# A change to a kernel

A Trainium2 kernel in raw Bass. Each change is traced through the code before it is run; then its result is given, and at the end why.

## The inputs

From the reference program:

~~~python
D_MODEL = 1024
BATCH = 1
SEQ = 256
DEPTH = 2
EPS = 1e-6
GLA_HEADS = 4
GLA_DK = 128
GLA_DV = 256
GLA_GATE_RANK = 16
GLA_GATE_TAU = 16.0
GLA_CHUNK = 64
GLA_PROJ = GLA_HEADS * (2 * GLA_DK + 2 * GLA_DV) + GLA_GATE_RANK
SWA_HEADS = 16
SWA_KV_HEADS = 4
SWA_GROUP = SWA_HEADS // SWA_KV_HEADS
SWA_HEAD_DIM = 64
SWA_WINDOW = 128
SWA_BLOCK = 128
ROT_DIM = SWA_HEAD_DIM // 4
ROPE_THETA = 500000.0
PEER_HEADS = 8
PEER_N_KEYS = 128
PEER_EXPERTS = PEER_N_KEYS * PEER_N_KEYS
PEER_TOPK = 16
PEER_QDIM = 256
PEER_BLOCK = 128
CHUNK = 64
Q_BLOCK = 128
D_FF = 4 * D_MODEL
A_HEADS = 4
A_DQK = 128
A_DV = D_MODEL // A_HEADS
B_HEADS = 8
B_NOPE = 128
B_ROPE = 64
B_VDIM = D_MODEL // B_HEADS
B_QLORA = 384
B_KVLORA = 256
ROPE_THETA_2 = 10000.0
N_A = DEPTH // 2
N_B = DEPTH - N_A
A_PROJ = A_HEADS * (2 * A_DQK + A_DV) + D_MODEL + 2 * A_HEADS
_drawn_inputs = setup_inputs
def setup_inputs(seed=0):
    out = dict(first_inputs(seed))
    for name, value in second_inputs(seed + 1).items():
        if name != "x":
            out[name + "_2"] = value
    return out
def setup_inputs(seed=0):
    import zlib
    import numpy as np
    out = dict(_drawn_inputs(seed))
    spreads = {}
    factors = {'norm_g': 3.314,
     'gla_b_g2': 4.359,
     'gla_norm_g': 7.062,
     'kv_mod_b': 6.407,
     'kv_norm_g': 8.0,
     'swa_sinks': 8.0,
     'mod_b_2': 2.682,
     'norm_g_2': 3.094,
     'a_head_norm_2': 8.0,
     'b_q_norm_2': 8.0,
     'kv_mod_b_2': 8.0,
     'kv_norm_2': 8.0,
     'kv_lora_norm_2': 8.0}
    for name, (base, spread) in spreads.items():
        noise = np.random.default_rng([zlib.crc32(name.encode()), seed]).standard_normal(out[name].shape)
        drawn = base * np.exp(spread * noise) if base else spread * noise
        out[name] = __import__('jax').numpy.asarray(drawn.astype(out[name].dtype))
    for name, factor in factors.items():
        out[name] = (out[name] * factor).astype(out[name].dtype)
    return out
~~~

## The kernel

This version passes the check below. Parts that the changes do not touch are left out, as marked.

~~~python
from contextlib import ExitStack
import numpy as np
import concourse.bass as bass
from concourse import mybir
from concourse.alu_op_type import AluOpType as ALU
ACT = mybir.ActivationFunctionType
AX = mybir.AxisListType.X
F32 = mybir.dt.float32
I32 = mybir.dt.int32
U32 = mybir.dt.uint32
F32R = mybir.dt.float32r
BF16 = mybir.dt.bfloat16
P = 128
D = 1024
DC = D // P
# ... lines 16 to 26 left out
PEER_H, KEYS, TOPK = 8, 128, 16
N_EXP = KEYS * KEYS
# ... lines 29 to 59 left out
LOOP_STRIPS = 6
# ... lines 61 to 91 left out
def build(nc, io, marks):
    new_marks = {}
    with ExitStack() as ctx:
        def sb(name, shape, dt=F32):
            return ctx.enter_context(nc.sbuf_tensor(name, shape, dt))
        def sem(name):
            return ctx.enter_context(nc.semaphore(name))
# ... lines 99 to 114 left out
        gate = sb("gate", [P, KEYS * SEQ])
# ... lines 116 to 119 left out
        subk = sb("subk", [P, 2, 2, KEYS])
# ... lines 121 to 130 left out
        after = sb("after", [P, 2 * P])
# ... lines 132 to 153 left out
                self.buf, self.at = buf, at
            def take(self, *shape):
                n = int(np.prod(shape))
                ap = self.buf[:, self.at:self.at + n]
                self.at += n
                if len(shape) == 2:
                    return ap.rearrange("p (a b) -> p a b", a=shape[0])
                if len(shape) == 3:
                    return ap.rearrange("p (a b c) -> p a b c", a=shape[0], b=shape[1])
                if len(shape) == 4:
                    return ap.rearrange("p (a b c d) -> p a b c d", a=shape[0], b=shape[1], c=shape[2])
                return ap
        def bc(ap, *shape):
            return ap.to_broadcast([P, *shape])
        common = Area(gate)
        xn = common.take(NT, D)
        row = common.take(D)
        diag = common.take(8, P)
        yT = common.take(DC, SEQ)
        LAYER = common.at
        assert (LAYER, LAYER - DC * SEQ) == (LAYER_AT, Y_AT)
        fin_row = yT.rearrange("p a b -> p (a b)")[:, 0:D]
        kept = gate[:, LAYER:LAYER + NT * D].rearrange("p (a b) -> p a b", a=NT)
        vector_steps, scalar_steps, tensor_steps, gpsimd_steps = (
            sem("vector_steps"), sem("scalar_steps"), sem("tensor_steps"), sem("gpsimd_steps"))
        slab_landed = [[sem(f"slab_landed{j}_{e}") for e in range(2)] for j in range(RING)]
        slab_used = sem("slab_used")
        hi_made, lo_made = sem("hi_made"), sem("lo_made")
        gate_lo_made = sem("gate_lo_made")
        hi_free, lo_free = sem("hi_free"), sem("lo_free")
        banks_free = sem("routes_banks_free")
        x_kept, x_back = sem("x_kept"), sem("x_back")
        sems = {"V": vector_steps, "A": scalar_steps, "T": tensor_steps, "G": gpsimd_steps, "S": slab_used, "L": lo_free}
        cols_landed, inputs_landed = sem("cols_landed"), sem("inputs_landed")
        gla_in_landed = sem("gla_inputs_landed")
        head_norm_landed = sem("head_norm_landed")
        first_mod_landed = [[sem(f"first_mod_landed_{q}{k}") for k in range(DC)] for q in ("scalar", "gpsimd")]
        first_mod_used = sem("first_mod_used")
        mod_landed = [sem("mod_landed0"), sem("mod_landed1")]
        mod_used = sem("mod_used")
        strip_added = sem("strip_added")
        strip_summed = sem("strip_summed")
        strip_stored = sem("strip_stored")
        u_drained, u_copied, u_added = sem("u_drained"), sem("u_copied"), sem("u_added")
        hot_rows, hot_cols = sem("hot_rows"), sem("hot_cols")
        hot_equal = sem("hot_equal")
        mlp_drained, mlp_squared, hid_made = sem("mlp_drained"), sem("mlp_squared"), sem("hid_made")
        routes_full = sem("routes_full")
        out_written = sem("out_written")
        class Steps:
            def __init__(self, eng, key):
                self.eng, self.key, self.n, self.seen = eng, key, 0, {}
            def step(self, mark=None):
                self.n += 1
                if mark:
                    new_marks[mark] = (self.key, self.n)
                return 1
            def wait_ge(self, semaphore, value):
                if self.seen.get(id(semaphore), 0) < value:
                    self.seen[id(semaphore)] = value
                    self.eng.wait_ge(semaphore, value)
        def when(mark):
            key, value = marks.get(mark, ("V", 1))
            return sems[key], value
        def slab_done(s, mark=None):
            if mark:
                new_marks[mark] = ("S", PLAIN[s])
            return 1
        def ps_reg(bank, col, n):
            return ps[:, bank, col:col + n]
        G0 = Area(gate, LAYER)
        gla_wgl = G0.take(DC, 16)
        gla_wg2 = G0.take(512)
        gla_ng = G0.take(DV)
        first_mod = G0.take(DC, D)
        first_acc = [gate[:, n * D:(n + 1) * D] for n in (2, 3, 2, 3)]
        ang = G0.take(NT, 40)
        angq = G0.take(NT, 40)
        GLA_AT = G0.at
        def load_inputs_sync(sp):
            sp.dma_start(cols[:, :], io["cols"]).then_inc(cols_landed, 16)
            sp.dma_start(x[:, :, :], io["x"]).then_inc(inputs_landed, 16)
            sp.dma_start(rows[:, :], io["rows"][0, 0:N_ROWS_KEPT].partition_broadcast(P)).then_inc(inputs_landed, 16)
            sp.dma_start(pos_i[:, :], io["pos"]).then_inc(inputs_landed, 16)
            sp.dma_start(subk[:, :, :, :], io["subk"]).then_inc(inputs_landed, 16)
            sp.dma_start(w_gates[:, :, :], io["w_gates"]).then_inc(inputs_landed, 16)
            sp.dma_start(gla_wgl, io["w_gl"]).then_inc(inputs_landed, 16)
            sp.dma_start(gla_wg2[0:16], io["w_g2"]).then_inc(inputs_landed, 16)
            sp.dma_start(gla_ng, io["rows"][0, ROWS["gla_norm"]:ROWS["gla_norm"] + DV].partition_broadcast(P)).then_inc(inputs_landed, 16)
        ALL_INPUTS = 8 * 16
        def col(name, i=0):
            return cols[:, COLS[name] + 8 * i:COLS[name] + 8 * i + 8]
# ... lines 246 to 249 left out
                    if s:
                        eng.wait_ge(first_mod_used, (s - 1) * DC + k + 1)
                    eng.dma_start(first_mod[:, k, :], io["mod"][s * DC + k]).then_inc(first_mod_landed[s >= 2][k], 16)
        def first_mod_vector(v, strips):
            v.wait_ge(*when("c_act"))
            for s in strips:
                for k in range(DC):
                    first_chunk_vector(v, s, k)
        def first_chunk_vector(v, s, k):
            acc = first_acc[s]
            v.eng.wait_ge(first_mod_landed[s >= 2][k], 16 * (s + 1 - 2 * (s >= 2)))
            w = first_mod[:, k, :]
            if k == 0:
                if s in (2, 3):
                    v.wait_ge(*when(f"first_strip{s - 2}.sum"))
                ins = nc.vector.tensor_scalar(acc, w, c_act[:, 0:1], None, ALU.mult)
            else:
                v.eng.wait_ge(first_mod_used, s * DC + k)
                ins = nc.vector.scalar_tensor_tensor(out=acc, in0=w, scalar=c_act[:, k:k + 1], in1=acc,
                                                     op0=ALU.mult, op1=ALU.add)
            ins.then_inc(first_mod_used, 1)
        def first_chunks_vector(v, first, last):
            for n in range(first, last):
                first_chunk_vector(v, 2 + n // DC, n % DC)
        def first_mod_store(v, strips, bank):
            v.wait_ge(*when(f"first_strip{strips[-1]}.sum"))
            for n, s in enumerate(strips):
                nc.vector.tensor_tensor(modc[:, s, :], ps_reg(bank, 8 * n, 8),
                                        cols[:, COLS["mod_b"] + 8 * s:COLS["mod_b"] + 8 * s + 8], ALU.add) \
                    .then_inc(vector_steps, v.step(f"first_strip{s}"))
        def strip_sum_tensor(acc, bank, at=0):
            for j in range(8):
                last = nc.tensor.matmul(ps[:, bank, at + j:at + j + 1], acc[:, j * P:(j + 1) * P], ones[:, 0:1],
                                        start=True, stop=True)
            return last
        def first_mod_tensor(t, strips, bank):
            for mark in free[bank]:
                t.wait_ge(*when(mark))
            for n, s in enumerate(strips):
                t.eng.wait_ge(first_mod_used, (s + 1) * DC)
                strip_sum_tensor(first_acc[s], bank, 8 * n) \
                    .then_inc(tensor_steps, t.step(f"first_strip{s}.sum"))
            free[bank] = [f"first_strip{strips[-1]}"]
        def strip_loads_gpsimd(pool, l):
# ... lines 294 to 308 stand in the diff
            if k == 0:
                ins = nc.vector.tensor_scalar(mod_acc, mod_slots[0], c_act[:, c0:c0 + 1], None, ALU.mult)
            else:
                v.eng.wait_ge(mod_used, q + (before + k))
                ins = nc.vector.scalar_tensor_tensor(out=mod_acc, in0=mod_slots[k % 2],
                                                     scalar=c_act[:, c0 + k:c0 + k + 1], in1=mod_acc,
                                                     op0=ALU.mult, op1=ALU.add)
            ins.then_inc(mod_used, 1)
        def strip_store_vector(v, l, n):
            v.eng.wait_ge(strip_summed, n + (l * LOOP_STRIPS + 1))
            s = n + V_FIRST[l]
            nc.vector.tensor_tensor(
                modc[:, bass.ds(s, 1), :].rearrange("p a n -> p (a n)"), ps_reg(7, 0, 8),
                cols[:, bass.ds(s * 8 + COLS["mod_b"], 8)], ALU.add).then_inc(strip_stored, 1)
        side_landed = [sem(f"side_landed{n}") for n in range(4)]
        side_slots = [small[:, n * D:(n + 1) * D] for n in range(4)]
        def side_acc(s):
            for strips in SIDE_STRIPS.values():
                if s in strips:
                    at_ = KEYS * SEQ - (len(strips) - strips.index(s)) * D
                    return gate[:, at_:at_ + D]
        def side_loads_gpsimd(g, stage):
            for s in SIDE_STRIPS[stage]:
                for k in range(DC):
                    n = SIDE.index(s) * DC + k
                    if n >= 4:
                        g.wait_ge(*when(f"side{n - 4}"))
                    g.eng.dma_start(side_slots[n % 4], io["mod"][PLACE[s] * DC + k]).then_inc(side_landed[n % 4], 16)
        def side_chunks_vector(v, stage, first, last):
            for q in range(first, last):
                s, k = SIDE_STRIPS[stage][q // DC], q % DC
                n = SIDE.index(s) * DC + k
                c = k + (0 if s < MOD2[0] else 8)
                acc = side_acc(s)
                v.eng.wait_ge(side_landed[n % 4], 16 * (n // 4 + 1))
                if k == 0:
                    ins = nc.vector.tensor_scalar(acc, side_slots[n % 4], c_act[:, c:c + 1], None, ALU.mult)
                else:
                    v.wait_ge(vector_steps, v.n)
                    ins = nc.vector.scalar_tensor_tensor(out=acc, in0=side_slots[n % 4], scalar=c_act[:, c:c + 1],
                                                         in1=acc, op0=ALU.mult, op1=ALU.add)
                ins.then_inc(vector_steps, v.step(f"side{n}"))
        def side_sums_tensor(t, stage, bank, first=0, last=None):
            for mark in free[bank]:
                t.wait_ge(*when(mark))
            for m, s in enumerate(SIDE_STRIPS[stage][first:last]):
# ... lines 355 to 357 left out
        def side_stores_vector(v, stage, bank, first=0, last=None):
            strips = SIDE_STRIPS[stage][first:last]
# ... lines 360 to 365 left out
        def row_from_col(v_or_t, name, source, bank, who):
            if who == "V":
                v = v_or_t
                v.wait_ge(vector_steps, v.n)
                nc.vector.tensor_tensor(diag, ident[:, :].unsqueeze(1).to_broadcast([P, 8, P]),
                                        source.unsqueeze(2).to_broadcast([P, 8, P]), ALU.mult) \
# ... lines 372 to 397 left out
        def stats_scalar(a, name, after, src=None, n=D, parts=NT):
# ... lines 399 to 483 left out
        def turned_vector(v, name, dst, mul=None, add=None, bank=0, chunks=DC, out=None):
            for c in range(chunks):
# ... lines 486 to 489 left out
                elif add is None:
# ... lines 491 to 500 left out
        def gemm_T(t, name, weights, blocks, chunks, src, ready, bank=0, nbanks=4):
            per = min(blocks, 4 if chunks == 3 else SLAB // (chunks * P))
            for b in range(blocks):
# ... lines 504 to 517 left out
                elif b % 2:
# ... lines 519 to 559 left out
        def tile_gemm_M(t, name, weights, slabs, hi, lo, hi_mark, lo_mark, banks, width=D, last_by_tile=False):
# ... lines 561 to 585 left out
            if last_by_tile:
                for kind in (((split_hi, hi), (split_lo, hi)), ((split_hi, lo),)):
                    for b in range(2):
                        for w, src in kind:
# ... lines 590 to 595 left out
                            elif src is lo:
# ... lines 597 to 656 left out
        def splits_scalar(a, name, first, last):
            for b in range(first, last):
# ... lines 659 to 671 left out
        def less_splits_vector(v, name, first, last):
            for b in range(first, last):
# ... lines 674 to 894 left out
        assert S1.at <= KEYS * SEQ
# ... lines 896 to 1051 left out
        def gla_vector(v):
# ... lines 1053 to 1090 left out
            nc.vector.tensor_tensor(restart.rearrange("p (n c) -> p n c", c=CHUNK),
                                    b4[:, :, CHUNK - 1:CHUNK].to_broadcast([P, H_GLA * NCH, CHUNK]), b4,
# ... lines 1093 to 1123 left out
            for i in range(NT):
# ... lines 1125 to 1128 left out
                nc.vector.copy_predicated(st, gmask_f.bitcast(U32).unsqueeze(1).to_broadcast([P, H_GLA, P]),
# ... lines 1130 to 1151 left out
            nc.vector.tensor_tensor(og.rearrange("p a (h e) -> p (a h) e", e=DV),
                                    og.rearrange("p a (h e) -> p (a h) e", e=DV),
                                    gla_ng.unsqueeze(1).to_broadcast([P, NT * H_GLA, DV]), ALU.mult) \
                .then_inc(vector_steps, v.step())
            less_splits_vector(v, "gla_out", 0, 2)
            row_from_col(v, "g1_0", modc[:, PLACE[MOD1[0] + G1], :], 0, "V")
            for i in range(NT):
                heads_var_vector(v, "gla.r", i)
                v.wait_ge(*when(f"gla.oc{i}0"))
                v.wait_ge(*when(f"gla.oc{i}1"))
                heads_gated_vector(v, "gla.r", i, o_, og, "gla.gated")
            row_store(v, "g1_0", 0)
            turned_lo_vector(v, "gla.on", yT_lo, gla_y, bank=4)
            first_chunks_vector(v, 16, 18)
            for n in range(18, 24):
                less_splits_vector(v, "gla_out", n - 16, n - 15)
                first_chunks_vector(v, n, n + 1)
            v.wait_ge(vector_steps, v.n)
            tile_residual_vector(v, "gla_out", "n2_0", 1)
        SCORES = 112 * SEQ
        scores = gate[:, SCORES:].rearrange("p (t g n) -> p t g n", t=NT, g=2 * PEER_H)
        peer_qT = gate[:, 80 * SEQ:(80 + 2 * PEER_H) * SEQ].rearrange("p (g n) -> p g n", g=2 * PEER_H)
        A = Area(small)
        e_sel = A.take(3, NT, HK)
        top_v = A.take(2 * PEER_H, TOPK)
        top_if = A.take(2 * PEER_H, TOPK)
        top_i = A.take(2 * PEER_H * TOPK).bitcast(U32).rearrange("p (a b) -> p a b", b=TOPK)
        cand = A.take(TOPK * TOPK)
        cand2 = A.take(TOPK * TOPK)
        c_i = A.take(HK).bitcast(U32)
        c_part = A.take(HK).bitcast(U32)
        c_pf = A.take(HK)
        match = A.take(4, TOPK, TOPK)
        s_left = cand2[:, 0:KEYS]
        assert A.at <= 4224
        B = Area(small)
        HALF = KEYS // 2
        GROUP = 8
        W_PARTS = 3
        def take_bf16(*shape):
            n = int(np.prod(shape))
            ap = B.take(n // 2).bitcast(BF16)
            return ap.rearrange("p (a b) -> p a b", a=shape[0]) if len(shape) == 2 else ap
        PAIR = 2
        selT = take_bf16(2 + W_PARTS, SEQ * PAIR).rearrange("p n (t q) -> p n t q", q=PAIR)
        keys_bf = take_bf16(1, KEYS)[:, 0, :]
        hot_c = [take_bf16(GROUP, KEYS) for _ in range(2)]
        hot_r = [[take_bf16(GROUP, HALF) for _ in range(W_PARTS)] for _ in range(2)]
        w_left = B.take(SEQ)
        assert B.at <= 4224
        def split_gemm_T(t, name, weights, blocks, hi, lo, nbanks=4, source=None):
            for b in range(blocks):
                tile = TILE0[weights] + b
                bk = (b // 2) % nbanks
                out = ps[:, bk, (b % 2) * SEQ:(b % 2 + 1) * SEQ]
                if b % 2 == 0:
                    for mark in free[bk]:
                        t.wait_ge(*when(mark))
                t.eng.wait_ge(hi_made, tile + 1)
                tile = TILE0[weights] + b
                def passes(w, part, src, chunks=range(DC)):
                    for c in chunks:
                        t.wait_ge(*when(f"{source or name}.{part}{c}"))
                        ins = nc.tensor.matmul(out, w[:, b % 2, c * P:(c + 1) * P], src[:, c, :],
                                               start=(c == 0 and w is split_hi and src is hi),
                                               stop=(c == DC - 1 and w is split_lo))
                        if b and c == 0 and w is split_lo:
                            ins.then_inc(hi_free, 1)
                    return ins
                passes(split_hi, "hi", hi)
                if b:
                    passes(split_hi, "lo", lo)
                t.eng.wait_ge(lo_made, tile + 1)
                if b:
                    passes(split_lo, "hi", hi).then_inc(lo_free, 1)
                else:
                    passes(split_lo, "hi", hi, range(DC - 1))
                    passes(split_hi, "lo", lo).then_inc(hi_free, 1)
                    passes(split_lo, "hi", hi, range(DC - 1, DC)).then_inc(lo_free, 1)
                if b % 2:
                    new_marks[f"{name}.full{b // 2}"] = ("L", 2 + tile + 1)
                    free[bk] = [f"{name}.out{b // 2}"]
        def peer_score_tensor(t, l):
            split_gemm_T(t, f"pq{l}", f"peer_q{l}", 2 * PEER_H, hT_hi, hT_lo)
            for i in range(NT):
                for g in range(2 * PEER_H):
                    bk = 4 + (4 * i + g // 4) % 4
                    if g % 4 == 0:
                        for mark in free[bk]:
                            t.wait_ge(*when(mark))
                        t.wait_ge(*when(f"pq{l}.out{min(7, 2 * (g // 4) + 1)}"))
                    ins = nc.tensor.matmul(ps[:, bk, (g % 4) * KEYS:(g % 4 + 1) * KEYS], peer_qT[:, g, i * P:(i + 1) * P],
                                           subk[:, l, g % 2, :], start=True, stop=True)
                    if g % 4 == 3:
                        ins.then_inc(tensor_steps, t.step(f"sc{l}.full{i}{g // 4}"))
# ... lines 1247 to 1268 left out
            with t.eng.Fori(0, 3) as i:
# ... lines 1270 to 1292 left out
            def routed(i):
                for j in range(8):
                    routes_group_tensor(t, i * 8 + (2 * l * GROUPS + j - GROUPS), j % 2)
# ... lines 1296 to 1301 left out
            with t.eng.Fori(4, 8) as i:
                routed(i)
            t.seen.clear()
        def strip_sum(t, chunks_used):
            t.eng.wait_ge(mod_used, chunks_used)
# ... lines 1307 to 1317 left out
        def split_lo_gpsimd(g, name, i0, i1):
            g.eng.wait_ge(lo_made, i0 * 8 + TILE0[name])
            with g.eng.Fori(i0, i1) as i:
# ... lines 1321 to 1338 left out
        def peer_score_scalar(a, l):
# ... lines 1340 to 1375 left out
            def late_step(i, first):
                for j in range(8):
                    for e in range(2):
                        split_hi_scalar(a, f"u{l}", i, j, e, 8)
                    if j == 0 and first:
                        drain(i - 1, 7)
                        continue
                    if j >= 2 or not first:
                        late_gelu(i if j >= 2 else i - 1, (j - 2) % 8)
                    late_copy(i if j else i - 1, (j - 1) % 8)
            def step(i, first=False):
                for j in range(8):
                    for e in range(2):
                        if j or not first:
# ... lines 1390 to 1392 left out
                    elif not first:
                        drain(i - 1, 7)
                    if j == 4 and isinstance(i, int) and i == 3:
# ... lines 1396 to 1399 left out
            with a.eng.Fori(1, 3) as i:
# ... lines 1401 to 1404 left out
            with a.eng.Fori(5, 8) as i:
# ... lines 1406 to 1419 left out
        def peer_choose_vector(v, l):
# ... lines 1421 to 1437 left out
            for i in range(NT):
# ... lines 1439 to 1444 left out
                for h in range(PEER_H):
                    v.wait_ge(vector_steps, v.n)
                    nc.vector.tensor_tensor(
                        cand.rearrange("p (a b) -> p a b", a=TOPK),
                        top_v[:, 2 * h, :].unsqueeze(2).to_broadcast([P, TOPK, TOPK]),
                        top_v[:, 2 * h + 1, :].unsqueeze(1).to_broadcast([P, TOPK, TOPK]), ALU.add) \
# ... lines 1451 to 1454 left out
                for part, (op, n) in enumerate(((ALU.logical_shift_right, 4), (ALU.bitwise_and, 15))):
# ... lines 1456 to 1459 left out
                    for hh in range(2):
                        cut = slice(hh * 64, hh * 64 + 64)
                        ranks = match.rearrange("p a b c -> p (a b) c")
                        nc.vector.tensor_tensor(
                            ranks, c_pf[:, cut].unsqueeze(2).to_broadcast([P, 4 * TOPK, TOPK]),
                            iota[:, 0:TOPK].unsqueeze(1).to_broadcast([P, 4 * TOPK, TOPK]), ALU.is_equal) \
# ... lines 1466 to 1468 left out
                        nc.vector.tensor_tensor(
                            match, match, ids.unsqueeze(2).to_broadcast([P, 4, TOPK, TOPK]), ALU.mult) \
# ... lines 1471 to 1477 left out
            nc.vector.tensor_copy(big.unsqueeze(2), w[:, :, 0:1]).then_inc(vector_steps, v.step())
            v.wait_ge(vector_steps, v.n)
            nc.vector.tensor_tensor(w, w, big.unsqueeze(2).to_broadcast([P, NT * PEER_H, TOPK]), ALU.subtract) \
                .then_inc(vector_steps, v.step(f"chosen{l}"))
            v.wait_ge(*when(f"weights{l}.exp"))
            nc.vector.tensor_reduce(big, w, AX, ALU.add).then_inc(vector_steps, v.step())
            v.wait_ge(vector_steps, v.n)
            nc.vector.reciprocal(stat[:, 16:32], big).then_inc(vector_steps, v.step())
            v.wait_ge(vector_steps, v.n)
            nc.vector.tensor_tensor(w, w, stat[:, 16:32].unsqueeze(2).to_broadcast([P, NT * PEER_H, TOPK]), ALU.mult) \
                .then_inc(vector_steps, v.step(f"weights{l}"))
            for i in range(NT):
                v.wait_ge(*when(f"sel{l}.turned{i}"))
                if i == 0:
                    v.wait_ge(*when(f"sel{l}.turned1"))
                for n in range(2):
                    nc.vector.tensor_copy(selT[:, n, i * P:(i + 1) * P, :],
                                          ps[:, 4 + i, n * P:(n + 1) * P].unsqueeze(2).to_broadcast([P, P, PAIR])) \
                        .then_inc(vector_steps, v.step(f"selT{l}"))
                nc.vector.tensor_copy(w_left[:, i * P:(i + 1) * P], ps[:, 4 + i, 2 * P:3 * P]) \
                    .then_inc(vector_steps, v.step(f"selT{l}"))
            if l == 0:
                first_mod_store(v, (5,), 6)
            nc.vector.tensor_copy(keys_bf, iota[:, :]).then_inc(vector_steps, v.step())
            v.wait_ge(vector_steps, v.n)
            for n in range(W_PARTS):
                nc.vector.tensor_copy(selT[:, 2 + n, :, :], w_left.unsqueeze(2).to_broadcast([P, SEQ, PAIR])) \
                    .then_inc(vector_steps, v.step())
                v.wait_ge(vector_steps, v.n)
                if n < W_PARTS - 1:
                    nc.vector.tensor_tensor(w_left, w_left, selT[:, 2 + n, :, 0], ALU.subtract) \
                        .then_inc(vector_steps, v.step())
                    v.wait_ge(vector_steps, v.n)
        def peer_turn_tensor(t, l):
            t.wait_ge(*when(f"weights{l}"))
            for i in range(NT):
                for mark in free[4 + i]:
                    t.wait_ge(*when(mark))
                for part in range(3):
                    ins = nc.tensor.transpose(ps[:, 4 + i, part * P:(part + 1) * P], e_sel[:, part, i, :], ident[:, :])
                ins.then_inc(tensor_steps, t.step(f"sel{l}.turned{i}"))
        GROUPS = SEQ // 8
        def at(ap2d, i, step, off, n):
# ... lines 1521 to 1549 stand in the diff
            gv = gate[:, :].rearrange("p (n t) -> p n t", t=SEQ)[:, (p % 2) * HALF:(p % 2 + 1) * HALF, :]
            if isinstance(i, int):
                dst = gv[:, :, 64 * i + 8 * j:64 * i + 8 * j + 8]
            else:
                dst = gv[:, :, bass.ds(i * 64 + 8 * j, 8)]
            nc.vector.tensor_tensor(dst, dst, ps[:, 5 + j % 2, :].rearrange("p (t n) -> p n t", t=8),
                                    ALU.mult).then_inc(banks_free, 1)
        STRIP_CHUNKS = [[0], [1], [2], [3, 4], [5], [6], [7], []]
        def routed_slab_vector(v, name, l, i, j, first, with_strip=False):
            odd = name[0] == "v"
            p = 2 * l + odd
            routes_group_vector(v, p, i, j, first)
            if first and j == 0 and not odd:
                v.eng.wait_ge(lo_made, TILE0[name] + TILES // 2)
            for e in range(2):
                split_lo_vector(v, name, i, j + (0 if odd else 32), e)
            if first and j == 1:
                v.eng.wait_ge(u_drained, (l + 1) * 68 if odd else l * 68 + 4 + 32)
            if not odd and not (first and j == 0):
                u_sum_vector(v, l, i if j else i - 1, (j - 1) % 8)
            if j:
                routes_merge_vector(v, p, i, j - 1)
            elif not first:
                routes_merge_vector(v, p, i - 1, 7)
            if odd and with_strip:
                strip_part_vector(v, l, i, j)
        def u_sum_vector(v, l, i, j):
            v.eng.wait_ge(u_copied, i * 8 + (l * 32 + j + 1))
            u = u_part[:, :, :]
            bank = 2 * (j % 2)
            nc.vector.tensor_tensor(u, u, ps[:, bank:bank + 2, SEQ:2 * SEQ], ALU.add).then_inc(u_added, 1)
        def strip_part_vector(v, l, i, j):
            for k in STRIP_CHUNKS[j]:
                strip_chunk_vector(v, l, i * DC - 2 * DC, k, 8 * l)
            if j == 7:
                strip_store_vector(v, l, i - 2)
        def peer_routes_vector(v, l):
            for name in (f"u{l}", f"v{l}"):
                for j in range(8):
                    routed_slab_vector(v, name, l, 0, j, True)
                for i0, i1 in ((1, 2), (2, 4)):
                    with v.eng.Fori(i0, i1) as i:
                        for j in range(8):
                            routed_slab_vector(v, name, l, i, j, False, i0 == 2)
                if name[0] == "u":
                    u_sum_vector(v, l, 3, 7)
                routes_merge_vector(v, 2 * l + (name[0] == "v"), 3, 7)
            v.eng.wait_ge(lo_free, TILE0[f"v{l}"] + 2 + LAYER // SEQ)
            row_from_col(v, f"g2_{l}", modc[:, PLACE[MOD1[l] + G2], :], 5, "V")
            def slab(i, j):
                for e in range(2):
                    split_lo_vector(v, f"v{l}", i, j, e)
                strip_part_vector(v, l, i, j)
            with v.eng.Fori(4, 7) as i:
                for j in range(8):
                    slab(i, j)
            for j in range(8):
                slab(7, j)
                if j == 1:
                    v.seen.clear()
                    row_store(v, f"g2_{l}", 5)
                if l and j == 2:
                    row_from_col(v, "fin", col("fin"), 5, "V")
                if l and j == 5:
                    row_store(v, "fin", 5, fin_row)
            v.seen.clear()
        def routes_group_tensor(t, n_group, r):
            t.eng.wait_ge(hot_rows, n_group + 1)
            t.eng.wait_ge(hot_cols, n_group + 1)
            t.eng.wait_ge(banks_free, n_group + 1)
            for n in range(8):
                for m in range(W_PARTS):
                    ins = nc.tensor.matmul(ps[:, 5 + r % 2, n * HALF:(n + 1) * HALF], hot_c[r % 2][:, n, :],
                                           hot_r[r % 2][m][:, n, :], start=(m == 0), stop=(m == W_PARTS - 1))
            ins.then_inc(routes_full, 1)
        def peer_out_tensor(t, l):
            t.eng.wait_ge(u_added, (l + 1) * 32 + 2)
            for b in range(4):
                for n in range(4):
                    nc.tensor.matmul(ps[:, b, n * P:(n + 1) * P], zeros[:, :], zeros[:, :], start=(n == 0), stop=True,
                                     skip_group_check=True)
            first_tile = TILE0[f"v{l}"]
            before = LOOP_STRIPS * DC * l
            def body(i, routes, strip):
                for j in range(8):
                    if routes:
                        routes_group_tensor(t, i * 8 + ((2 * l + 1) * GROUPS + j), j % 2)
                    if l and isinstance(i, int) and (i, j) == (7, 4):
                        row_from_col(t, "fin", None, 5, "T")
                    if j == 7 and strip:
                        strip_sum(t, i * DC + (before - DC))
                    if isinstance(i, int) and i == j == 7:
                        last_slab()
                        continue
                    for e in range(2):
                        tile = first_tile + 2 * j + e
                        t.eng.wait_ge(hi_made, i * 16 + (tile + 1))
                        for w, g in ((split_hi, gate_hi), (split_hi, gate_lo), (split_lo, gate_hi)):
                            if g is gate_lo:
                                t.eng.wait_ge(gate_lo_made, i * 16 + (TILES * l + 2 * j + e + 1))
                            if w is split_lo:
                                t.eng.wait_ge(lo_made, i * 16 + (tile + 1))
                            for n in range(NT):
                                for nb in range(2):
                                    ins = product(e, w, g, n, nb)
                                    if n == 0 and nb == 0 and w is split_lo:
                                        ins.then_inc(hi_free, 1)
                        ins.then_inc(lo_free, 1)
            def product(e, w, g, n, nb):
                return nc.tensor.matmul(ps[:, 2 * nb + n, :], g[:, e, n * P:(n + 1) * P],
                                        w[:, e, nb * BANK:(nb + 1) * BANK],
                                        start=False, stop=True, skip_group_check=True)
            def last_slab():
                kinds = ((split_hi, gate_hi), (split_hi, gate_lo), (split_lo, gate_hi))
                for e in range(2):
                    tile = first_tile + TILES - 2 + e
                    t.eng.wait_ge(hi_made, tile + 1)
                    t.eng.wait_ge(gate_lo_made, TILES * (l + 1) - 1 + e)
                    for w, g in kinds:
                        if w is split_lo:
                            t.eng.wait_ge(lo_made, tile + 1)
                        for nb in range(2):
                            ins = product(e, w, g, 0, nb)
                            if e and w is split_lo:
                                ins.then_inc(tensor_steps, t.step(f"peer{l}.res.full{2 * nb}"))
                for nb in range(2):
                    for e in range(2):
                        for w, g in kinds:
                            ins = product(e, w, g, 1, nb)
                            if nb and g is gate_lo:
                                ins.then_inc(hi_free, 1)
                        if nb:
                            ins.then_inc(lo_free, 1)
# ... lines 1683 to 1685 left out
            for i0, i1, routes, strip in ((1, 2, True, False), (2, 4, True, True), (4, 7, False, True)):
                with t.eng.Fori(i0, i1) as i:
# ... lines 1688 to 1693 left out
            t.eng.wait_ge(strip_stored, (l + 1) * LOOP_STRIPS)
            for b in range(4):
                free[b] = [f"peer{l}.res.out{b}"]
        def peer_out_scalar(a, l):
# ... lines 1698 to 1700 left out
            for half in range(2):
                a.eng.wait_ge(banks_free, (2 * l + 1 + half) * GROUPS + 2)
                with a.eng.Fori(4 * half, 4 * half + 4) as i:
# ... lines 1704 to 1707 left out
        def peer_out_vector(v, l):
            v.eng.wait_ge(strip_stored, (l + 1) * LOOP_STRIPS)
# ... lines 1710 to 1718 left out
        def rope_vector(v, buf, i, half, off, tmp):
            heads = buf.shape[1]
            x1, x2 = buf[:, :, 0:half], buf[:, :, half:2 * half]
            s, c = (trig[:, n, i, off:off + half].unsqueeze(1).to_broadcast([P, heads, half]) for n in range(2))
# ... lines 1723 to 1758 left out
        def scores_tensor(t, at_, products, ready):
            for mark in ready:
                t.wait_ge(*when(mark))
            for i in range(NT):
                for g in range(at_.groups[i]):
# ... lines 1764 to 1766 left out
                    pairs = [products(at_.per[i] * g + hh, i, kt) for hh in range(at_.per[i]) for kt in range(i + 1)]
                    kinds = len(pairs[0])
                    for n in range(kinds):
                        for m in range(len(pairs)):
                            ins = nc.tensor.matmul(ps[:, bk, m * P:(m + 1) * P], *pairs[m][n], start=(kinds == 1 or n == m == 0),
# ... lines 1772 to 1802 left out
        def softmax_vector(v, at_, dst, scale, mask, sinks, in_waits, ahead=4):
            nm, H = at_.name, at_.heads
            def logits(i, part):
                per = at_.groups[i] // 2
                for g in range(part * per, (part + 1) * per):
# ... lines 1808 to 1810 left out
                    nc.vector.scalar_tensor_tensor(
                        out=at_.prob[i][:, hs, :],
                        in0=ps[:, at_.bank["s", i, g], :].rearrange("p (h k) -> p h k", k=n), scalar=scale,
                        in1=mask(i).unsqueeze(1).to_broadcast([P, at_.per[i], n]), op0=ALU.mult, op1=ALU.add) \
# ... lines 1815 to 1871 left out
        def attended_vector(v, at_, dst, i, in_waits):
            nm, hb = at_.name, at_.heads // 2
            v.wait_ge(vector_steps, v.n)
            for b in range(2):
                in_waits[b]()
                v.wait_ge(*when(f"{nm}.o{i}.{b}"))
                nc.vector.tensor_tensor(
                    dst[:, i, b * BANK:(b + 1) * BANK].rearrange("p (h e) -> p h e", h=hb),
                    ps[:, at_.bank["o", i, b], :].rearrange("p (h e) -> p h e", h=hb),
                    at_.st[:, i, RD, b * hb:(b + 1) * hb].unsqueeze(2).to_broadcast([P, hb, at_.dv]), ALU.mult) \
# ... lines 1882 to 1891 left out
        assert W.at <= KEYS * SEQ
        assert W.at == SWA_KV_AT
        part_tmp = gate[:, W.at + DC * SEQ:W.at + DC * SEQ + 2 * SEQ].rearrange("p (a b) -> p a b", a=2)
        assert W.at + DC * SEQ + 2 * SEQ <= KEYS * SEQ - 2 * D
# ... lines 1896 to 2040 left out
        assert L.at == ML_AT and L.at + 3 * DC * SEQ <= KEYS * SEQ - 3 * D
        assert L.at <= KEYS * SEQ
# ... lines 2043 to 2136 left out
        def mlstm_vector(v):
# ... lines 2138 to 2152 left out
            nc.vector.tensor_tensor(ml_g, ps[:, 4, 0:16].rearrange("p (a b) -> p a b", a=NT),
                                    gb.unsqueeze(1).to_broadcast([P, NT, 8]), ALU.add) \
# ... lines 2155 to 2170 left out
            nc.vector.tensor_tensor(ml_diag.rearrange("p a b c -> p (a b) c"),
                                    ident[:, :].unsqueeze(1).to_broadcast([P, NT * H_GLA, P]),
                                    ml_r.rearrange("p a b -> p (a b)").unsqueeze(2)
                                    .to_broadcast([P, NT * H_GLA, P]), ALU.mult) \
                .then_inc(vector_steps, v.step("ml.diag"))
            less_splits_vector(v, "ml_o", 0, 1)
            for i in range(NT):
                for kt in range(i + 1):
                    v.wait_ge(*when(f"ml.rows{kt}"))
                    mask = after[:, P:2 * P] if kt == i else after[:, 0:P]
                    nc.vector.tensor_tensor(mls.prob[i][:, :, kt * P:(kt + 1) * P],
                                            ps[:, 6 + kt, :].rearrange("p (a b) -> p a b", a=H_GLA),
                                            mask.unsqueeze(1).to_broadcast([P, H_GLA, P]), ALU.add) \
# ... lines 2184 to 2257 left out
        def ffn2_less_vector(v, l, first, last):
            for b in range(first, last):
# ... lines 2260 to 2263 left out
        def mlp_tensor(t, l):
# ... lines 2265 to 2284 left out
            def ffn1_step(i):
                for j in range(4):
                    t.eng.wait_ge(mlp_drained, i * 4 + (l * 20 + j + 1))
                    for e in range(2):
                        tile = TILE0[f"ffn1_{l}"] + 2 * j + e
                        out = ps[:, j, e * SEQ:(e + 1) * SEQ]
                        if isinstance(i, int) and j == e == 0:
# ... lines 2292 to 2306 left out
            with t.eng.Fori(1, MLP_STEPS) as i:
# ... lines 2308 to 2312 left out
            def product(first, e, w, h, c0, n, nb):
                return nc.tensor.matmul(ps[:, 4 + 2 * nb + n, :], h[:, c0, n * P:(n + 1) * P],
                                        w[:, e, nb * BANK:(nb + 1) * BANK],
                                        start=(first and h is hid_hi and w is split_hi),
# ... lines 2317 to 2367 left out
        def mlp_scalar(a, l, after_):
# ... lines 2369 to 2401 left out
            with a.eng.Fori(2, MLP_STEPS) as i:
# ... lines 2403 to 2409 left out
            with a.eng.Fori(1, MLP_STEPS) as i:
# ... lines 2411 to 2415 left out
        def mlp_vector(v, l):
# ... lines 2417 to 2428 left out
            def squares(i, j):
                h = hid[:, j, :]
                hi, lo = (part[:, bass.ds(i * 8 + 2 * j, 2), :].rearrange("p a b -> p (a b)")
# ... lines 2432 to 2448 left out
            with v.eng.Fori(1, MLP_STEPS) as i:
# ... lines 2450 to 2478 left out
        assert M_.at <= KEYS * SEQ
# ... lines 2480 to 2531 left out
        def mla_vector(v):
# ... lines 2533 to 2552 left out
            for i in range(NT):
                rope_vector(v, ckv[:, i, LORA_KV:].unsqueeze(1), i, ROT2, ROT1, tmp_m)
            v.wait_ge(vector_steps, v.n)
            for i in range(NT):
                nc.vector.tensor_copy(k_r[:, i, :].rearrange("p (a b) -> p a b", a=2),
                                      ckv[:, i, LORA_KV:].unsqueeze(1).to_broadcast([P, 2, ROPE])) \
# ... lines 2559 to 2613 left out
        def _(sp):
# ... lines 2615 to 2628 left out
            for k, (a, end, tiles) in enumerate(spans):
# ... lines 2630 to 2636 left out
                if end - a > 4:
                    with sp.Fori(1, (end - a) // RING) as i:
                        for j in range(RING):
                            for e in range(2):
                                sp.wait_ge(*used_up(a, tiles, i * RING + (j - RING), e))
                                sp.dma_start(ring[:, (a + j) % RING, halves[e]],
                                             io["stream"][bass.ds(i * RING + (a + j), 1), :, halves[e]]
# ... lines 2644 to 2806 left out
~~~

## The check

Each version is built for the chip and then run in the instruction-level simulator with its race detector on. The run must end, and the outputs must be finite and agree with the reference within bounds. A version can fail by a data race, a semaphore race, a deadlock, NaN or inf, wrong values, a read of memory that it has not written, or a refusal by the build. The simulator fills memory that was never written with NaN and refuses most reads of bytes that still belong to an earlier tile.

## Change 1, to the kernel above

~~~diff
--- before.py
+++ after.py
@@ -294,15 +294,28 @@
             def load(i, k):
                 pool.dma_start(mod_slots[k % 2], io["mod"][bass.ds(i * DC + (V_FIRST[l] * DC + k), 1), :, :]
                                .rearrange("a p n -> (a p) n")).then_inc(mod_landed[k % 2], 16)
+            def load_when_used(i, k):
+                if l or not isinstance(i, int) or i or k >= 2:
+                    pool.wait_ge(mod_used, i * DC + (l * LOOP_STRIPS * DC + k - 1))
+                load(i, k)
+            def hot_cols_gpsimd(n):
+                pool.wait_ge(routes_full, (2 * l + 1) * GROUPS + n - 1)
+                nc.gpsimd.tensor_tensor(pairs(hot_c[n % 2]), of_key(0, KEYS), of_token(1, KEYS, n // 8, n % 8),
+                                        ALU.is_equal).then_inc(hot_cols, 1)
+            hot_cols_gpsimd(0)
+            hot_cols_gpsimd(1)
             pool.wait_ge(u_drained, (l + 1) * 68)
-            for k in range(DC):
-                if l or k >= 2:
-                    pool.wait_ge(mod_used, l * LOOP_STRIPS * DC + k - 1)
-                load(0, k)
-            with pool.Fori(1, LOOP_STRIPS) as i:
+            load_when_used(0, 0)
+            load_when_used(0, 1)
+            for n in range(2, 32):
+                hot_cols_gpsimd(n)
+                if n > 16:
+                    load_when_used((n - 15) // DC, (n - 15) % DC)
+            for m in range(17, 3 * DC):
+                load_when_used(m // DC, m % DC)
+            with pool.Fori(3, LOOP_STRIPS) as i:
                 for k in range(DC):
-                    pool.wait_ge(mod_used, i * DC + (l * LOOP_STRIPS * DC + k - 1))
-                    load(i, k)
+                    load_when_used(i, k)
         def strip_chunk_vector(v, l, q, k, c0):
             before = l * LOOP_STRIPS * DC
             v.eng.wait_ge(mod_landed[k % 2], q * 8 + (8 * before + 16 * (k // 2) + 16))
@@ -1521,29 +1534,30 @@
             if isinstance(i, int):
                 return ap2d[:, i * step + off:i * step + off + n]
             return ap2d[:, bass.ds(i * step + off, n)]
+        def pairs(ap):
+            return ap.rearrange("p t (k q) -> p t k q", q=PAIR)
+        def of_key(k0, n):
+            return keys_bf[:, k0:k0 + n].rearrange("p (k q) -> p k q", q=PAIR).unsqueeze(1) \
+                .to_broadcast([P, GROUP, n // PAIR, PAIR])
+        def of_token(m, n, i, j):
+            if isinstance(i, int):
+                ap = selT[:, m, 64 * i + 8 * j:64 * i + 8 * j + 8, :]
+            else:
+                ap = selT[:, m, bass.ds(i * 64 + 8 * j, 8), :]
+            return ap.unsqueeze(2).to_broadcast([P, GROUP, n // PAIR, PAIR])
         def routes_group_vector(v, p, i, j, first):
             r = j % 2
             if not (first and j < 2 and p == 0):
                 v.eng.wait_ge(routes_full, i * 8 + (p * GROUPS + j - 1))
-            def pairs(ap):
-                return ap.rearrange("p t (k q) -> p t k q", q=PAIR)
-            def of_key(k0, n):
-                return keys_bf[:, k0:k0 + n].rearrange("p (k q) -> p k q", q=PAIR).unsqueeze(1) \
-                    .to_broadcast([P, GROUP, n // PAIR, PAIR])
-            def of_token(m, n):
-                if isinstance(i, int):
-                    ap = selT[:, m, 64 * i + 8 * j:64 * i + 8 * j + 8, :]
-                else:
-                    ap = selT[:, m, bass.ds(i * 64 + 8 * j, 8), :]
-                return ap.unsqueeze(2).to_broadcast([P, GROUP, n // PAIR, PAIR])
             equal = pairs(hot_r[r][0])
-            nc.vector.tensor_tensor(equal, of_key((p % 2) * HALF, HALF), of_token(0, HALF),
+            nc.vector.tensor_tensor(equal, of_key((p % 2) * HALF, HALF), of_token(0, HALF, i, j),
                                     ALU.is_equal).then_inc(hot_equal, 1)
-            nc.vector.tensor_tensor(pairs(hot_c[r]), of_key(0, KEYS), of_token(1, KEYS),
-                                    ALU.is_equal).then_inc(hot_cols, 1)
+            if p % 2 == 0:
+                nc.vector.tensor_tensor(pairs(hot_c[r]), of_key(0, KEYS), of_token(1, KEYS, i, j),
+                                        ALU.is_equal).then_inc(hot_cols, 1)
             v.eng.wait_ge(hot_equal, i * 8 + (p * GROUPS + j + 1))
             for m in reversed(range(W_PARTS)):
-                ins = nc.vector.tensor_tensor(pairs(hot_r[r][m]), equal, of_token(2 + m, HALF), ALU.mult)
+                ins = nc.vector.tensor_tensor(pairs(hot_r[r][m]), equal, of_token(2 + m, HALF, i, j), ALU.mult)
             ins.then_inc(hot_rows, 1)
         def routes_merge_vector(v, p, i, j):
             v.eng.wait_ge(routes_full, i * 8 + (p * GROUPS + j + 1))
~~~

### Trace

1. Hunks in order.
 - `strip_loads_gpsimd`: the strip loads are rearranged through `load_when_used`. A new `hot_cols_gpsimd(n)` on GpSimd writes `hot_c[n % 2]`, reads `keys_bf` and `selT[:, 1]`, waits on `routes_full` and increments `hot_cols`. Groups 0 and 1 stand before the wait on `u_drained`.
 - The loads of strips 0 to 2 are unrolled between groups, and `Fori` now starts at 3.
 - Routes helpers: `pairs`, `of_key` and `of_token` move to `build` scope, and `of_token` gains `i, j`.
 - `routes_group_vector`: the write of `hot_c[r]` and its `hot_cols` increment now run only when `p % 2 == 0`.

2. Do the loads still cover every chunk once? `(0,0)` and `(0,1)` come first. n = 17 gives chunk 2, n = 24 gives chunk 9 as `(1,1)`, and n = 31 gives chunk 16 as `(2,0)`. Then m = 17..23, and `Fori(3, 6)` gives 24..47. That is 48 chunks in rising order. Slot parity is k % 2 and DC is 8, so parity continues and the `mod_landed` counts of `strip_chunk_vector` still fit.

3. Are slots protected? Chunk q waits for `mod_used` at q − 1, that is, until chunk q − 2 has been consumed. Chunk 2 waits for 1, chunk 9 for 8 + 1 − 1 = 8, chunk 16 for 15. With l = 1, chunk 0 waits for 48 − 1 = 47. These are the former thresholds, so no slot is overwritten early.

4. Can GpSimd block on `mod_used` while TensorE needs a later group? At n = 17 the load waits for `mod_used` 1, from chunk 0 in Vector slab 16. That slab merges group 15 and needs nothing from GpSimd past group 16. At n = 20 the load of chunk 5 waits for 4, given in slab 19, whose merge needs group 18. At n = 24 the load waits for 8, given by chunk 7 in slab 22; its load was issued at n = 22. At n = 31 chunk 16 waits for 15, from chunk 14 in slab 29, which merges group 28. The strip store of slab 23 needs `strip_sum` after group 23, and columns 23 were issued before. No cycle shows. Placing groups 0 and 1 ahead of `u_drained` needs only `routes_full` 31 and 32, both reached in the u half.

5. Operands. The output is SBUF bf16 [P, 8, 64, 2], and both inputs are SBUF bf16 broadcasts, so the rule that GpSimd cannot touch PSUM is not met. The token index is int: n = 31 gives 64·3 + 8·7 = 248..255, inside SEQ = 256. `pairs` and the others are closures bound in `build`, and the Vector calls pass `i, j` to the multiplies as well. The Trainium skill does not say whether this compare is refused on GpSimd.

6. Are `keys_bf` and `selT` written before GpSimd reads them? The first read waits for `routes_full` 31. Group 30 on TensorE waited for `hot_rows` 31, which Vector posts after consuming the selections. Vector's own waits on `vector_steps` follow those writes. For the next layer's overwrite, `routes_merge_vector(v, 1, 3, 7)` waits for `routes_full` 64, which needs all 32 GpSimd groups. This closes.

7. Is `hot_c` reuse safe? For l = 0, n = 0 is group 32 and waits for 31, so group 30 has finished reading `hot_c[0]`. n = 1 waits for 32 and group 31 is done with `hot_c[1]`. n = 31 waits for 62, hence group 61 is done. Tile reuse is protected by the counts.

8. `hot_cols` now has two incrementing engines. Which increment meets which wait? Vector gives counts 1..32 for groups 0..31, GpSimd is meant to give 33..64, and then Vector 65..96. TensorE waits by number: `t.eng.wait_ge(hot_cols, n_group + 1)`.

9. Handover from GpSimd to Vector: group 64 on Vector follows the merge of group 63, which waited for `routes_full` 64. TensorE could complete group 63 only after the GpSimd columns. The increments are ordered.

10. Handover from Vector to GpSimd: group 31 on Vector (i = 3, j = 7, p = 0) waits for `routes_full` 24 + 0 + 6 = 30. GpSimd's group 32 waits for (1)·32 + 0 − 1 = 31, which says only that group 30 is complete. Group 30 needs `hot_cols` 31. Nothing in the wait of `hot_cols_gpsimd(0)` includes Vector's 32nd increment. After group 30 completes, Vector may still be on group 31's compare while GpSimd writes `hot_c[0]` and posts. Either engine can supply count 32.

11. Does another line restore the order? TensorE waits for `hot_rows` 32 before `hot_cols` 32, and Vector posts that row count after its column compare in a strict FIFO queue. This may keep the bytes of `hot_c[1]` right in practice. It orders TensorE after Vector, though, and not GpSimd's increment after Vector's. Vector's wait between them, `hot_equal`, covers the row compare only. The two candidate increments at 32 are still unordered with each other.

12. For comparison, the shared `lo_made` has explicit handovers: GpSimd waits for `i0 * 8 + TILE0[name]` before its part, and Vector waits for `TILE0[name] + TILES // 2`. `hot_cols` has no such wait. For l = 1 the same gap recurs: the GpSimd wait is 95, and Vector's group 95 waits for 94. Whatever the left-out GpSimd body runs earlier is not printed.

13. Weighing: loads, slots, bounds and progress all close. The unordered handover of `hot_cols` at 32 (and 96) exists on every schedule as a missing order, while wrong bytes are unlikely because of the `hot_rows` wait. The forecast is a semaphore race reported on `hot_cols`; the remaining chance of a pass rests on the checker accepting the preceding `hot_rows` wait.

Verdict before the run: it fails with a semaphore race (chance of passing: 23 in 100).

### Result

The version was refused by the build.

~~~text
AssertionError: tensor_tensor on nc.gpsimd: is_equal with in0 dt.bfloat16, in1 dt.bfloat16 and out dt.bfloat16 has no Pool-engine datapath: with a floating-point out the Pool engine runs only pow, or add, subtract and mult on floating-point inputs (neuron-cc: NCC_IBIR766 "the Pool engine only supports pow/add/subtract/mult for float TensorTensor", or NCC_IXCG966 / NCC_IXCG083 when in0 is a 32- or 64-bit integer); use nc.vector.tensor_tensor
  line 2669, in build: @block.gpsimd
  line 2682, in _: strip_loads_gpsimd(pool, l)
  line 305, in strip_loads_gpsimd: hot_cols_gpsimd(0)
  line 303, in hot_cols_gpsimd: nc.gpsimd.tensor_tensor(pairs(hot_c[n % 2]), of_key(0, KEYS), of_token(1, KEYS, n // 8, n % 8),
~~~

## Trying a fix

The build refuses line 303, reached from `hot_cols_gpsimd(0)`: `nc.gpsimd.tensor_tensor` with `ALU.is_equal`, both inputs and the output bf16. By the message, with a floating-point output this instruction on Pool runs only pow, or add, subtract and mult on floating-point inputs. Change 1 set this off by moving the column compare from Vector to GpSimd; step 5 left its legality open. A repair that keeps the columns on GpSimd has to form the 0/1 bf16 values legally, here by a `subtract` of key and token, exact in bf16 for the small whole indices, then a comparison of the difference with 0.0 by `tensor_scalar`, whose operand is no second tensor. The second reads the first, so a count stands between them. A GpSimd wait for Vector's 32 columns closes step 10's open handover of `hot_cols` at 32 and 96 as well.

~~~diff
--- before.py
+++ after.py
@@ -198,4 +198,5 @@
         hot_rows, hot_cols = sem("hot_rows"), sem("hot_cols")
         hot_equal = sem("hot_equal")
+        hot_diff = sem("hot_diff")
         mlp_drained, mlp_squared, hid_made = sem("mlp_drained"), sem("mlp_squared"), sem("hid_made")
         routes_full = sem("routes_full")
@@ -301,6 +302,10 @@
             def hot_cols_gpsimd(n):
                 pool.wait_ge(routes_full, (2 * l + 1) * GROUPS + n - 1)
-                nc.gpsimd.tensor_tensor(pairs(hot_c[n % 2]), of_key(0, KEYS), of_token(1, KEYS, n // 8, n % 8),
-                                        ALU.is_equal).then_inc(hot_cols, 1)
+                hot = pairs(hot_c[n % 2])
+                nc.gpsimd.tensor_tensor(hot, of_key(0, KEYS), of_token(1, KEYS, n // 8, n % 8),
+                                        ALU.subtract).then_inc(hot_diff, 1)
+                pool.wait_ge(hot_diff, l * GROUPS + n + 1)
+                nc.gpsimd.tensor_scalar(hot, hot, 0.0, None, ALU.is_equal).then_inc(hot_cols, 1)
+            pool.wait_ge(hot_cols, (2 * l + 1) * GROUPS)
             hot_cols_gpsimd(0)
             hot_cols_gpsimd(1)
~~~

The refused tensor-tensor compare is gone; the subtract is on the message's list, and `hot_diff` counts 1 to 32, then 33 to 64. The wait for `hot_cols` 32 and 96 orders GpSimd's first increment after Vector's last, and Vector needs nothing from GpSimd to reach it. The main risk is a second refusal, of the scalar compare on Pool, which the message does not mention. A conflict in left-out GpSimd lines is a smaller risk. A pass is likelier than not. Chance of passing: 72 in 100.

The patched version passed the check.

The run confirms that `subtract`, then `tensor_scalar` with `is_equal` against 0.0, is accepted on GpSimd and gives right values; the patched version was not run on a chip. The patch cures the refusal and keeps the columns on GpSimd, at the cost of a second instruction and a wait per group. The wait on `hot_cols` was not tested alone. That indices are small and whole rests on left-out lines. The try's words that Vector needs nothing from GpSimd to reach the wait's count are too wide: at the first slab of the u half Vector waits for `lo_made` at `TILE0[name] + TILES // 2`, a semaphore that GpSimd's `split_lo_gpsimd` shares. The new wait can be met only if the GpSimd work behind that count comes before it in the queue. That order is in left-out lines, and only the run's end speaks for it.

## Why change 1 failed

The rule is the message's: for a tensor-tensor instruction with a floating-point output, the operation and the operand dtypes together decide whether Pool can run it. `take_bf16` makes `hot_c`, `keys_bf` and `selT` bfloat16. Before the change this compare stood on `nc.vector`, where the message itself sends it. The assertion fires while the GpSimd block is being built, before any wait or count can matter.

On a chip. The build refuses this version, so no program exists and nothing reaches a chip.

The trace in hindsight. Step 5 fell short. It checked memory, dtype and bounds, left the legality of the compare open, and the verdict then gave that no weight. `ALU.is_equal` stood in the added lines and the `take_bf16` lines give bfloat16 for all three operands; knowing Pool's list of float operations would have decided it before any run.

Steps 8 to 12 put the verdict on a semaphore race on `hot_cols`. Their counts hold: GpSimd's first increment is ordered neither after TensorE's wait for 32 nor after Vector's 32nd increment, which that wait is meant to count. The build stopped first, and the patched version orders the handover, so no run showed a race.

Steps 2, 3 and 9 hold.

To carry over. When an elementwise instruction moves from Vector to GpSimd, check its ALU operation together with the operand dtypes against what the Pool engine runs, before tracing semaphores. By this message, a tensor-tensor instruction with a floating-point output leaves only pow, or add, subtract and mult on floating-point inputs, so a compare in that form is refused.
